# A change to a kernel

A Trainium2 kernel in raw Bass. Each change is traced through the code before it is run; then its result is given, and at the end why.

## The inputs

From the reference program:

~~~python
D_MODEL = 1024
BATCH = 1
SEQ = 256
DEPTH = 2
CHUNK = 64
N_BRANCH = 3
POOL_GROUPS = 4
POOL_GW = 128
POOL_W = POOL_GROUPS * POOL_GW
POOL_WINDOWS = (2, 4, 8, 16)
ML_HEADS = 4
ML_DH = 128
ML_W = ML_HEADS * ML_DH
CONV_W = 4
FOX_HEADS = 8
FOX_DH = 64
FOX_W = FOX_HEADS * FOX_DH
Q_BLOCK = 128
D_FF = 2816
N_EXPERTS = 8
TOP_K = 2
D_FF_EXPERT = 3584
MOE_BLOCK = 128
NORM_EPS = 1e-6
IN_SIZES = (POOL_W, ML_W, ML_W, ML_W, ML_W, ML_HEADS, ML_HEADS, FOX_W, FOX_W, FOX_W, FOX_HEADS, N_BRANCH * D_MODEL)
IN_W = sum(IN_SIZES)
N_DENSE = (DEPTH + 1) // 2
N_MOE = DEPTH // 2
DEPTH_2 = 1
HEAD_DIM = 64
RWKV_HEADS = 6
RWKV_W = RWKV_HEADS * HEAD_DIM
D_DECAY_LORA = 64
D_AAA_LORA = 64
D_GATE_LORA = 128
RWKV_SPLITS = (RWKV_W, RWKV_W, RWKV_W, D_DECAY_LORA, D_AAA_LORA, D_GATE_LORA)
RWKV_COLS = sum(RWKV_SPLITS)
GN_EPS = 64e-5
NSA_Q_HEADS = 6
NSA_KV_GROUPS = 2
NSA_Q_PER_KV = NSA_Q_HEADS // NSA_KV_GROUPS
NSA_W = NSA_Q_HEADS * HEAD_DIM
NSA_N_BRANCH = 3
CMP_LEN = 32
def setup_inputs(seed=0):
    out = dict(first_inputs(seed))
    for name, value in second_inputs(seed + 1).items():
        if name != "x":
            out[name + "_2"] = value
    return out
def setup_inputs(seed=0):
    import zlib
    import numpy as np
    out = dict(_drawn_inputs(seed))
    spreads = {}
    factors = {'ml_b_i': 64.0,
     'post_mix_norm_2': 3.577,
     'pre_ffn_norm_2': 3.566,
     'post_ffn_norm_2': 18.462,
     'rw_k_k_2': 27.071,
     'rw_k_a_2': 4.239,
     'rw_gn_w_2': 4.492,
     'rw_gn_b_2': 5.612,
     'cmp_pe_k_2': 64.0,
     'cmp_pe_v_2': 8.0,
     's5_lam_re_2': 64.0,
     's5_lam_im_2': 26.096,
     's5_log_dt_2': 27.136,
     's5_b_re_2': 37.088,
     's5_b_im_2': 36.808,
     's5_c_re_2': 35.6,
     's5_c_im_2': 36.2,
     'conv_b_2': 3.63,
     'ple_norm_2': 35.787}
    for name, (base, spread) in spreads.items():
        noise = np.random.default_rng([zlib.crc32(name.encode()), seed]).standard_normal(out[name].shape)
        drawn = base * np.exp(spread * noise) if base else spread * noise
        out[name] = __import__('jax').numpy.asarray(drawn.astype(out[name].dtype))
    for name, factor in factors.items():
        out[name] = (out[name] * factor).astype(out[name].dtype)
    return out
~~~

## The kernel

This version passes the check below. Parts that the changes do not touch are left out, as marked.

~~~python
from contextlib import ExitStack
import numpy as np
import concourse.bass as bass
from concourse import mybir
F32 = mybir.dt.float32
I32 = mybir.dt.int32
ALU = mybir.AluOpType
ACT = mybir.ActivationFunctionType
AX = mybir.AxisListType
P = 128
T = 256
TT = T // P
D = 1024
KD = D // P
SLOTS = 7
# ... lines 16 to 25 left out
N_EXPERTS, D_FFE = 8, 3584
# ... lines 27 to 29 left out
CHUNK = 64
GN_EPS = 64e-5
NSA_HEADS = 6
N_CMP, CMP_LEN, CMP_STRIDE = 15, 32, 16
# ... lines 34 to 38 left out
        self.sem, self.n = sem, 0
    def on(self, ins, by=1):
        ins.then_inc(self.sem, by)
        self.n += by
        return ins
class Engine:
    def __init__(self, eng, own):
        self.e, self.own = eng, Signal(own)
    def step(self, ins, signal=None):
        s = signal or self.own
        s.on(ins)
        self.e.wait_ge(s.sem, s.n)
    def wait(self, signal, n):
        self.e.wait_ge(signal.sem, n)
class Machine:
    def __init__(self, nc, a, ctx):
        self.nc, self.a, self.ctx = nc, a, ctx
        self.names = {}
        self.slots = SLOTS - 1
        sem = lambda name: ctx.enter_context(nc.semaphore(name))
# ... lines 59 to 65 stand in the diff
        self.plan, self.slot_of, self.load_no, self.last_use = [], [], [], []
        self.rotation, self.rotated = list(range(self.slots)), 0
        self.loads, self.newest = [0] * SLOTS, [None] * SLOTS
# ... lines 69 to 75 left out
    def sb(self, name, shape, dt=F32, ctx=None):
        self.made = self.names.get(name, 0)
        self.names[name] = self.made + 1
        name = f"{name}_{self.made}" if self.made else name
        return (ctx or self.ctx).enter_context(self.nc.sbuf_tensor(name, shape, dt))
    def signals(self, n):
        got = self.pools[self.turn][self.taken:self.taken + n]
        self.taken += n
        assert len(got) == n, "more semaphores than a pool has"
        return [Signal(s) for s in got]
    def sem(self):
        return self.signals(1)[0].sem
# ... lines 88 to 110 left out
        _, kt, n = self.plan[i]
# ... lines 112 to 131 left out
        ins = pe.matmul(out, lhsT, rhs, start=start, stop=stop, **kw)
# ... lines 133 to 155 left out
        for kind in (() if i else FOX_LEAD) + FOX_FIRST[i] + FOX_SECOND[i]:
# ... lines 157 to 164 left out
        for key, c in (("pool", C_POOL), ("mlq", C_MLQ), ("mlk", C_MLK), ("mlv", C_MLV), ("mlo", C_MLO),
                       ("fxq", C_FXQ), ("fxk", C_FXK), ("fxv", C_FXV)):
            m.add_slab((l, key), rows(w, c, 512), KD, 512)
        for kind, n in units_in_order():
# ... lines 169 to 188 left out
    for key, c, n in (("kv", C2_KC, 512), ("k", 384, 384), ("lora", C2_WL, 256), ("q", C2_Q, 384), ("kw", C2_KW, 274),
                      ("r", 0, 384), ("v", 768, 384), ("s5", C2_S5, 256)):
# ... lines 191 to 227 left out
def setup(m):
# ... lines 229 to 231 left out
    m.ident = m.sb("ident", [P, P])
# ... lines 233 to 247 left out
    with ExitStack() as ctx:
# ... lines 249 to 258 left out
        with nc.Block() as block:
            @block.sync
            def _(sp):
                for t in range(TT):
                    sp.dma_start(xin[:, t, :], a["x"][0, t * P:(t + 1) * P, :]).then_inc(m.load_in[5 * t], 16)
# ... lines 264 to 270 left out
            def _(g):
                k = Engine(g, chain.sem)
                k.step(g.memset(ptab, 0.0), consts)
                k.step(g.memset(m.ident[:], 0.0))
                k.step(g.affine_select(out=m.ident[:], in_=m.ident[:], compare_op=ALU.not_equal, fill=1.0, base=0,
                                       pattern=[[-1, P]], channel_multiplier=1), consts)
# ... lines 277 to 285 left out
                k.step(g.affine_select(out=x, in_=x, compare_op=ALU.is_ge, fill=0.0, base=0, pattern=[[-32, 4], [0, 64]],
                                       channel_multiplier=1))
                k.step(g.affine_select(out=x, in_=x, compare_op=ALU.is_ge, fill=0.0, base=31, pattern=[[32, 4], [0, 64]],
                                       channel_multiplier=-1))
                k.step(g.memset(m.onehot[:], 0.0))
                k.step(g.iota(iota_i[:], pattern=[[1, 16]], base=1, channel_multiplier=0))
                k.step(g.iota(m.dist[:, 0:128], pattern=[[-1, 128]], base=0, channel_multiplier=1,
                              allow_small_or_imprecise_dtypes=True))
                k.step(g.iota(m.dist[:, 128:384], pattern=[[-1, 256]], base=128, channel_multiplier=1,
                       allow_small_or_imprecise_dtypes=True))
                k.step(g.affine_select(out=m.pair_ones[0:64, :], in_=m.pair_ones[0:64, :], compare_op=ALU.is_ge, fill=0.0,
                                base=63, pattern=[[-1, P]], channel_multiplier=0))
                k.step(g.affine_select(out=m.pair_ones[64:128, :], in_=m.pair_ones[64:128, :], compare_op=ALU.is_ge, fill=0.0,
                                base=-64, pattern=[[1, P]], channel_multiplier=0))
                for x in (m.dist, m.cmask):
                    for c in (0, 256):
                        k.step(g.affine_select(out=x[:, c:c + P], in_=x[:, c:c + P], compare_op=ALU.is_ge, fill=BIG,
                                        base=0, pattern=[[-1, P]], channel_multiplier=1))
                for c in (0, 256):
                    k.step(g.affine_select(out=m.kmask[:, c:c + P], in_=m.kmask[:, c:c + P], compare_op=ALU.is_ge, fill=-BIG,
                                    base=0, pattern=[[1, P]], channel_multiplier=-1))
                k.step(g.affine_select(out=m.onehot[:], in_=m.onehot[:], compare_op=ALU.not_equal, fill=1.0, base=0,
                                pattern=[[-1, 8], [0, P]], channel_multiplier=1))
                k.step(g.affine_select(out=m.rowmod[:, 0:8], in_=m.rowmod[:, 0:8], compare_op=ALU.is_ge, fill=0.0, base=0,
                                       pattern=[[-16, 8]], channel_multiplier=1))
                k.step(g.affine_select(out=m.rowmod[:, 0:8], in_=m.rowmod[:, 0:8], compare_op=ALU.is_ge, fill=0.0, base=15,
                                       pattern=[[16, 8]], channel_multiplier=-1), consts)
            @block.tensor
            def _(pe):
                pe.wait_ge(consts.sem, 2)
                for t in range(TT):
                    pe.wait_ge(m.load_in[5 * t], 16)
# ... lines 318 to 322 left out
                pe.wait_ge(m.load_in[1], 16 * m.table_rows)
                t_done.on(pe.transpose(m.bank[0][:, 0:P], ptab[:, 0, :], m.ident[:]))
            @block.vector
            def _(v):
                k = Engine(v, v_done.sem)
# ... lines 328 to 339 left out
def load_table(m, act, t):
    r = 0
    for name, at, k in PARAM_ROWS[t]:
        act.dma_start(m.ptab[r:r + k, t, :], param_source(m.a, name, at, k)).then_inc(m.load_in[1], 16)
        r += k
    return len(PARAM_ROWS[t])
def load_rest(m, act):
    a = m.a
    for l in range(2):
        act.dma_start(m.small[0:4, l:l + 1], a["ml_b_i"][l:l + 1, :].rearrange("a h -> h a")).then_inc(m.load_in[0], 16)
        act.dma_start(m.small[0:4, 2 + l:3 + l], a["ml_b_f"][l:l + 1, :].rearrange("a h -> h a")).then_inc(m.load_in[0], 16)
        act.dma_start(m.small[0:8, 4 + l:5 + l], a["fox_b_f"][l:l + 1, :].rearrange("a h -> h a")).then_inc(m.load_in[0], 16)
    for t in range(1, 4):
        m.table_rows += load_table(m, act, t)
    act.dma_start(m.rbias[:], a["moe_b_router"][0:1, :].broadcast_to([P, 8])).then_inc(m.load_in[1], 16)
    act.wait_ge(m.load_in[0], 16 * 7)
def turn_rest(m, block):
    turned, = m.signals(1)
    @block.tensor
    def _(pe):
        pe.wait_ge(m.load_in[1], 16 * (m.table_rows + 1))
# ... lines 361 to 370 left out
def rmsnorm(m, src, dst, name, l=0, tmp=None, add_to=None, tiles=KD, width=D, extra=None):
    nc = m.nc
    with ExitStack() as ctx:
# ... lines 374 to 376 left out
        with nc.Block() as block:
# ... lines 378 to 392 left out
            def _(v):
                k_ = Engine(v, vchain.sem)
# ... lines 395 to 399 left out
                for k in range(tiles):
                    to = dst[:, k, :] if add_to is None else sq[:, k, :]
# ... lines 402 to 427 left out
    for j, (key, rhs, kt, outs) in enumerate(jobs):
# ... lines 429 to 458 left out
def first_projections(m, l, jobs, put, small_loads):
    nc = m.nc
    pairs = [(key, q, last) for key in jobs for q, last in ((0, False), (2, True))]
    with ExitStack() as ctx:
# ... lines 463 to 466 left out
        with nc.Block() as block:
# ... lines 468 to 489 left out
            def _(act):
# ... lines 491 to 493 left out
                act.activation(rstd[:], m.bank[7][:, 0:T // 4], ACT.Sqrt, scale=1.0 / D, bias=m.eps[:, 0:1]).then_inc(root_ready.sem, 1)
# ... lines 495 to 497 left out
            def _(v):
                k_ = Engine(v, vchain.sem)
# ... lines 500 to 563 left out
        kind, n = self.units[self.made]
# ... lines 565 to 592 left out
        kind, n = self.units[self.moved]
# ... lines 594 to 605 left out
def mixing(m, l):
    nc, a = m.nc, m.a
    m.ahead = 10 ** 6
    with ExitStack() as ctx:
        sb = lambda name, shape: m.sb(f"{name}_{l}", shape, ctx=ctx)
# ... lines 611 to 620 left out
        with ExitStack() as c2:
# ... lines 622 to 626 left out
            def small_loads(block):
                @block.scalar
                def _(act):
                    w = a["w_in"][l]
                    act.dma_start(wsm[:, :, 0:8], rows(w, C_MLI, 8)).then_inc(m.load_in[2], 16)
                    act.dma_start(wsm[:, :, 8:16], rows(w, C_FXF, 8)).then_inc(m.load_in[2], 16)
                    act.dma_start(wgrp[:], a["pool_w_grp"][l].rearrange("g c d -> c g d")).then_inc(m.load_in[2], 16)
                    act.wait_ge(m.load_in[2], 48 * (l + 1))
# ... lines 635 to 654 left out
def local_mixers(m, l, u, cs, dT, wgrp, wsm, y_pool, raw, qk, mv, mo, fq, gi, gf, ff):
    nc = m.nc
    with ExitStack() as ctx:
# ... lines 658 to 664 left out
        with nc.Block() as block:
# ... lines 666 to 698 left out
            def _(act):
                k = Engine(act, achain.sem)
# ... lines 701 to 722 left out
            def _(v):
                k = Engine(v, vchain.sem)
# ... lines 725 to 779 left out
def mlstm(m, l, ctx, qk, mv, mo, gi, gf, y_ml, fill):
    nc = m.nc
    sb = lambda name, shape: m.sb(f"{name}_{l}", shape, ctx=ctx)
# ... lines 783 to 794 left out
    with nc.Block() as block:
        @block.vector
        def _(v):
            k = Engine(v, vchain.sem)
# ... lines 799 to 805 left out
            def weigh(i):
                b = i % 2
                v.wait_ge(w_ready.sem, i + 1)
                v.wait_ge(qk_ready.sem, i + 1)
                k.step(v.scalar_tensor_tensor(out=Pm[:, b, :], in0=m.bank[2 + b][:, 0:384], scalar=ML_DH ** -0.5,
                                              in1=W[:, b, :], op0=ALU.mult, op1=ALU.mult), p_ready)
# ... lines 812 to 909 left out
def attention(m, name, ctx, heads, put, fill=None, early=None):
# ... lines 911 to 913 left out
    X = m.sb(f"X_{name}", [P, 2, 384], ctx=ctx)
# ... lines 915 to 917 left out
    sc_ready, vchain, s_ready, max_ready, x_ready, p_ready, pt_ready, pt_out, o_ready, o_out = m.signals(10)
# ... lines 919 to 923 left out
    with nc.Block() as block:
        @block.tensor
        def _(pe):
            def scores(i):
# ... lines 928 to 938 left out
                ins.then_inc(sc_ready.sem, 1)
# ... lines 940 to 942 left out
            for i in range(n):
# ... lines 944 to 953 left out
                pe.transpose(m.bank[2 + b][:, T:384], X[:, b, T:384], m.ident[:]).then_inc(pt_ready.sem, 1)
# ... lines 955 to 965 left out
        def _(v):
            k = Engine(v, vchain.sem)
            def soften(i):
                b = i % 2
                v.wait_ge(sc_ready.sem, i + 1)
# ... lines 971 to 1021 left out
class Early:
# ... lines 1023 to 1029 left out
    def weigh(self, g):
        k = Engine(g, self.chain.sem)
        merged, ml = (x[:, 0:4, :] for x in self.br)
        g.wait_ge(self.sig_ready.sem, 1)
        k.step(g.tensor_tensor(merged, merged, gate_of(self.gates, 0, 0), ALU.mult))
        g.wait_ge(self.sig_ready.sem, 2)
        k.step(g.tensor_tensor(ml, ml, gate_of(self.gates, 0, 1), ALU.mult))
        k.step(g.tensor_tensor(merged, merged, ml, ALU.add))
def merge(m, l, ctx, y_fox, gates, br):
# ... lines 1039 to 1041 left out
    with m.nc.Block() as block:
# ... lines 1043 to 1074 left out
        def _(v):
            k = Engine(v, vchain.sem)
# ... lines 1077 to 1099 left out
def gated_ffn(m, name, norm, l, keys, act_tile, act_tile_v, tail, extra_bufs, post=None, extra=None):
# ... lines 1101 to 1104 left out
    with ExitStack() as ctx:
# ... lines 1106 to 1113 left out
        with nc.Block() as block:
# ... lines 1115 to 1155 left out
            def _(act_e):
                k = Engine(act_e, achain.sem)
# ... lines 1158 to 1172 left out
            def _(v):
                k = Engine(v, vchain.sem)
# ... lines 1175 to 1239 left out
        for h, to in ((0, bufs[0][:, f % 2, :]), (1, bufs[1][:, 0, :])):
# ... lines 1241 to 1253 left out
CAP = 96
GRP = CAP // 32
N_EXTRA = 2 * T // (CAP + 1)
# ... lines 1257 to 1262 stand in the diff
    a = m.a
    for e in range(N_EXPERTS):
        for w, (b0, nb) in enumerate(waves(e)):
            for key, name in (("eg", "moe_w_gate"), ("eu", "moe_w_up")):
                for q in range(KD // 2):
                    src = a[name][0, e, q * 2 * P:(q + 1) * 2 * P, b0 * P:(b0 + nb) * P]
                    m.add_slab((key, e, w, q), src.rearrange("(k p) n -> p k n", p=P), 2, nb * P)
        for w, (b0, nb) in enumerate(waves(e)):
            for q in range(0, nb, 4):
                f, n = (b0 + q) * P, min(4, nb - q)
                m.add_slab(("ed", e, w, q // 4), a["moe_w_down"][0, e, f:f + n * P, :].rearrange("(k p) n -> p k n", p=P), n, D)
class Experts:
    def __init__(self, m, ctx):
        self.m = m
        sb = lambda name, shape, dt=F32: m.sb(f"moe_{name}", shape, dt, ctx=ctx)
        spare = m.ring[:, SLOTS - 1, :]
        self.h_tok = spare[:, 0:TT * D].rearrange("p (t n) -> p t n", t=TT)
        self.wd = spare[:, 2 * D:3 * D]
        self.some, self.most, self.hidden = (spare[:, 3 * D + i * T:3 * D + (i + 1) * T] for i in range(3))
        self.iota = sb("iota", [P, CAP])
        self.picked = spare[:, 2 * D:2 * D + GRP * T].rearrange("p (g n) -> p g n", g=GRP)
        self.token = spare[:, 2 * D + GRP * T:3 * D].rearrange("p (t n) -> p t n", t=TT)
        self.diag, self.part = sb("diag", [P, 32]), sb("part", [P, 1])
# ... lines 1286 to 1291 stand in the diff
        self.rowT = sb("rows", [8, 2, T])
        self.spread = sb("spread", [P, 2, N_EXPERTS + 1, T])
        self.steps = sb("steps", [1, 3 * N_STEPS + 1], I32)
        self.sel = sb("sel", [P, TT, CAP])
# ... lines 1296 to 1300 left out
        self.ye = sb("ye", [P, GRP, T])
# ... lines 1302 to 1306 left out
class Prepared:
    def __init__(self, m, ctx):
        self.m = m
        sb = lambda name, *shape: m.sb(f"prep_{name}", [P, *shape], ctx=ctx)[:]
# ... lines 1311 to 1315 left out
        spare = m.ring[:, SLOTS - 1, :]
# ... lines 1317 to 1326 left out
    def masks(self, g):
        k, blocks = Engine(g, self.gchain.sem), self.blocks
# ... lines 1329 to 1333 left out
        for i in range(7):
            w = 2 ** i
            x = blocks[:, i, :].rearrange("p (j w) -> p j w", w=w)
            k.step(g.affine_select(out=x, in_=x, compare_op=ALU.is_ge, fill=0.0, base=0,
                                   pattern=[[-w, P // w], [0, w]], channel_multiplier=1))
            k.step(g.affine_select(out=x, in_=x, compare_op=ALU.is_ge, fill=0.0, base=w - 1,
                                   pattern=[[w, P // w], [0, w]], channel_multiplier=-1))
        k.step(g.affine_select(out=self.up, in_=self.up, compare_op=ALU.is_gt, fill=0.0, base=0,
                               pattern=[[1, P]], channel_multiplier=-1))
        k.step(g.affine_select(out=self.upi, in_=self.upi, compare_op=ALU.is_ge, fill=0.0, base=0,
                               pattern=[[1, P]], channel_multiplier=-1))
        k.step(g.affine_select(out=self.low, in_=self.low, compare_op=ALU.is_gt, fill=0.0, base=0,
                               pattern=[[-1, P]], channel_multiplier=1))
# ... lines 1347 to 1358 left out
    def load(self, act):
        m, a = self.m, self.m.a
        act.dma_start(self.ldt, a["s5_log_dt_2"][0:1, :].broadcast_to([P, S5_G])).then_inc(m.load_in[6], 16)
        for i, x in enumerate(("re", "im")):
            b = a[f"s5_b_{x}_2"][0].rearrange("(t g) s c -> (g s) t c", g=2)
            c = a[f"s5_c_{x}_2"][0].rearrange("(h g) c s -> (g c) h s", h=2)
            for half in range(2):
                act.dma_start(self.Bn[i][:, :, half, :], b).then_inc(m.load_in[7], 16)
                act.dma_start(self.Cn[i][:, :, half, :], c).then_inc(m.load_in[7], 16)
    def scalar(self, act, part):
        m = self.m
        DT, MAG, TH, ABR, ABI, FR, FI, T0, T1, T2, T3, LR, LI = (self.pr[:, i, :] for i in range(13))
        if part == 0:
            act.wait_ge(m.load_in[6], 16)
# ... lines 1373 to 1381 left out
    def vector(self, v, part):
        m, NT, Bn, Bf, Cn, fib = self.m, self.NT, self.Bn, self.Bf, self.Cn, self.fib
        DT, MAG, TH, ABR, ABI, FR, FI, T0, T1, T2, T3, LR, LI = (self.pr[:, i, :] for i in range(13))
        k = Engine(v, self.vchain.sem)
# ... lines 1386 to 1414 left out
        v.wait_ge(m.load_in[7], 16 * 8)
# ... lines 1416 to 1438 left out
def route(m, x):
    nc, a = m.nc, m.a
    with ExitStack() as ctx:
        sb = lambda name, shape, dt=F32: m.sb(f"route_{name}", shape, dt, ctx=ctx)
# ... lines 1443 to 1448 left out
        with nc.Block() as block:
            @block.sync
            def _(sp):
                sp.dma_start(wr[:], a["moe_w_router"][0].rearrange("(k p) e -> p k e", p=P)).then_inc(m.load_in[3], 16)
                m.prefetch(sp)
            @block.gpsimd
            def _(g_):
                k = Engine(g_, gchain.sem)
                k.step(g_.memset(tri[:], 1.0))
                k.step(g_.affine_select(out=tri[:], in_=tri[:], compare_op=ALU.is_gt, fill=0.0, base=0,
                                        pattern=[[1, P]], channel_multiplier=-1))
                k.step(g_.iota(x.iota[:], pattern=[[1, CAP]], base=0, channel_multiplier=0,
                               allow_small_or_imprecise_dtypes=True), consts)
                k.step(g_.iota(x.slot[:], pattern=[[32, GRP]], base=0, channel_multiplier=1,
                               allow_small_or_imprecise_dtypes=True))
                for c in range(1, 4):
                    k.step(g_.tensor_scalar(x.slot[32 * c:32 * c + 32, :], x.slot[32 * c:32 * c + 32, :], -32.0 * c, None, ALU.add))
                for i in range(2):
                    k.step(g_.iota(x.ids[:, i, :], pattern=[[1, N_EXPERTS]], base=1 - i, channel_multiplier=0,
                                   allow_small_or_imprecise_dtypes=True))
# ... lines 1469 to 1472 left out
                k.step(g_.iota(x.stepf[:, 2 * N_STEPS + 1:3 * N_STEPS], pattern=[[0, N_EXTRA], [1, D_FFE // P]], base=0,
                               channel_multiplier=0, allow_small_or_imprecise_dtypes=True))
            @block.tensor
            def _(pe):
                pe.wait_ge(m.load_in[3], 16)
# ... lines 1478 to 1482 left out
                for j in range(TT * KD):
                    t, k = divmod(j, KD)
                    pe.transpose(m.bank[1 + j // 4][:, (j % 4) * P:(j % 4 + 1) * P], m.hT[:, k, t * P:(t + 1) * P],
                                 m.ident[:]).then_inc(hturn.sem, 1)
# ... lines 1487 to 1506 left out
            def _(v):
                k = Engine(v, vchain.sem)
# ... lines 1509 to 1537 left out
def experts(m, x, prep):
    nc = m.nc
    G, U, DN = m.bank[0:3], m.bank[3:6], m.bank[6:8]
    SC = [m.bank[i] for i in range(4)]
    chunk = lambda ap, cg, nb: ap.rearrange("p (b c r) -> p c b r", c=4, r=32)[:, cg]
    gath, he_ready, g_ready, sg_ready, u_ready, mul_done, at_ready, d_done, ye_ready, sc_ready, added, sel_ready, selT_ready, \
# ... lines 1544 to 1549 stand in the diff
    def count(eng):
        eng.wait_ge(steps_ready.sem, 1)
        return eng.value_load(x.steps[0:1, 3 * N_STEPS:3 * N_STEPS + 1], min_val=1, max_val=N_STEPS)
    half = GRP * 2
    with nc.Block() as block:
        @block.tensor
        def _(pe):
# ... lines 1557 to 1583 left out
            def contract(e, w):
                nb = waves(e)[w][1]
                for b in range(nb):
                    s = m.slab(pe, ("ed", e, w, b // 4))
                    for g in range(GRP):
                        for cg in range(4):
                            first, last = w == 0 and b == 0, w == 1 and b == nb - 1
                            end = last and g == GRP - 1 and cg == 3
                            m.mm(pe, DN[g // 2][32 * cg:32 * cg + 32, (g % 2) * T:(g % 2 + 1) * T], x.actT[w][:, g, b, :],
                                 s[:, b % 4, cg * T:(cg + 1) * T], first and g % 2 == 0, last, d_done if end else None,
# ... lines 1594 to 1602 stand in the diff
                            r = slice(32 * cg, 32 * cg + 32)
                            end = hf == 1 and g == GRP - 1 and cg == 3
                            m.mm(pe, SC[cg][:, hf * T:(hf + 1) * T], x.ye[r, g, hf * P:(hf + 1) * P], x.selT[r, g, :],
                                 g == 0, g == GRP - 1, sc_ready if end else None, skip_group_check=True)
# ... lines 1607 to 1612 left out
            for i, src in enumerate((x.pos, x.g)):
                for t in range(TT):
                    c = i * T + t * P
                    m.mm(pe, m.bank[6][0:8, c:c + P], src[:, t, :], m.ident[:], True, True,
# ... lines 1617 to 1624 stand in the diff
                    spread(0)
                expand("eu", e, 0, U, u_ready)
                if e == 0:
# ... lines 1628 to 1642 left out
                else:
                    pe.wait_ge(ye_ready.sem, 2 * e)
                pe.wait_ge(at_ready.sem, half * e + GRP)
                contract(e, 0)
                pe.wait_ge(mul_done.sem, half * e + half)
# ... lines 1648 to 1655 stand in the diff
            m.settle(pe, sc_ready)
            with pe.Fori(0, count(pe)) as i:
                pe.wait_ge(w_in.sem, i * 48 + 48)
# ... lines 1659 to 1668 left out
        def _(act):
# ... lines 1670 to 1675 left out
            act.wait_ge(rows_ready.sem, 1)
            act.activation(x.rowT[:], m.bank[6][0:8, :].rearrange("p (a n) -> p a n", a=2), ACT.Copy).then_inc(rows_out.sem, 1)
            for e in range(N_EXPERTS):
# ... lines 1679 to 1686 stand in the diff
                        act.wait_ge(mul_done.sem, half * e + GRP * w)
                    for g in range(GRP):
                        act.activation(x.sg[:, g, 0:32 * nb], G[g][:, 0:32 * nb], ACT.Silu).then_inc(sg_ready.sem, 1)
                    if e == 0:
                        spread_out(2 * w)
                        spread_out(2 * w + 1)
                if e == 1:
                    prep.load(act)
# ... lines 1695 to 1701 stand in the diff
                act.activation(x.most, m.bank[4][:, 0:T], ACT.Silu).then_inc(sig_ready.sem, 1)
        @block.vector
        def _(v):
            k = Engine(v, vchain.sem)
            def gathered(e):
# ... lines 1707 to 1713 left out
                ins.then_inc(he_ready.sem, 1)
            def located(e):
                v.wait_ge(gath.sem, e + 1)
                diag = x.diag[:].rearrange("p (g n) -> p g n", g=1).broadcast_to([P, GRP, 32])
                k.step(v.tensor_tensor(x.found[:], m.bank[4][:, 0:CAP].rearrange("p (g n) -> p g n", g=GRP), diag, ALU.mult))
                k.step(v.tensor_reduce(x.where[:], x.found[:], AX.X, ALU.add))
                v.tensor_scalar(x.index[:, e % 2, :], x.where[:].rearrange("p g a -> p (g a)"), x.part[:], None, ALU.add)\
# ... lines 1721 to 1734 stand in the diff
                ins.then_inc(added.sem, 1)
            def plan_steps():
                wide = lambda ap: ap.rearrange("p (a c) -> p a c", a=1).broadcast_to([1, N_EXTRA, N_EXPERTS])
                nf = D_FFE // P
                v.memset(x.rank[:], 1.0)
                k.step(v.tensor_scalar(x.active[:], x.count[:], float(CAP), None, ALU.is_gt))
                k.step(v.tensor_tensor_scan(x.rank[:], x.rank[:], x.active[:], 0.0, ALU.mult, ALU.add))
                jn = x.ids[:, 0, 0:N_EXTRA].rearrange("p (j a) -> p j a", a=1).broadcast_to([1, N_EXTRA, N_EXPERTS])
                k.step(v.tensor_tensor(x.eq[:], wide(x.rank[:]), jn, ALU.is_equal))
# ... lines 1744 to 1746 left out
                for i in range(2):
                    to = x.stepf[:, i * N_STEPS + 1:(i + 1) * N_STEPS].rearrange("p (j f) -> p j f", f=nf)
                    v.tensor_copy(to, x.job[:].rearrange("p (j a) -> p j a", a=1).broadcast_to([1, N_EXTRA, nf]))
                k.step(v.tensor_scalar(x.stepf[:, 3 * N_STEPS:], x.rank[:, N_EXPERTS - 1:], float(nf), 1.0, ALU.mult, ALU.add))
                v.tensor_copy(x.steps[:], x.stepf[:]).then_inc(steps_ready.sem, 1)
                v.tensor_scalar(x.spread[:, 0, N_EXPERTS, :], x.spread[:, 0, N_EXPERTS - 1, :], -1.0, float(2 * CAP - 1),
                                ALU.mult, ALU.add)
                v.tensor_copy(x.spread[:, 1, N_EXPERTS, :], x.spread[:, 1, N_EXPERTS - 1, :])
            k.step(v.tensor_reduce(x.diag[:], m.ident[:].rearrange("p (c n) -> p n c", c=4), AX.X, ALU.add))
            gathered(0)
            for e in range(N_EXPERTS):
                if e:
# ... lines 1759 to 1764 stand in the diff
                        v.wait_ge(at_ready.sem, half * e + GRP * w)
                    for g in range(GRP):
                        v.wait_ge(sg_ready.sem, half * e + GRP * w + g + 1)
                        v.tensor_tensor(x.act[:, g, 0:32 * nb], x.sg[:, g, 0:32 * nb], U[g][:, 0:32 * nb], ALU.mult)\
                            .then_inc(mul_done.sem, 1)
                    for g in range(GRP):
# ... lines 1771 to 1776 stand in the diff
                            ins = v.tensor_scalar(x.sel[:, t, :], x.iota[:], x.pos[:, t, e + 1:e + 2], None, ALU.is_equal)
# ... lines 1778 to 1791 stand in the diff
                v.scalar_tensor_tensor(out=x.some, in0=one(0), scalar=float(CAP), in1=one(1), op0=ALU.is_ge,
                                       op1=ALU.mult).then_inc(some_ready.sem, 1)
                v.wait_ge(pair_ready.sem, i + 1)
# ... lines 1795 to 1800 left out
                for q in range(4):
                    ins = v.tensor_tensor(m.xT[:, 2 * q:2 * q + 2, :], m.xT[:, 2 * q:2 * q + 2, :],
                                          m.bank[q][:].rearrange("p (c n) -> p c n", c=2), ALU.add)
# ... lines 1804 to 1811 stand in the diff
                          allow_small_or_imprecise_dtypes=True), token_ready)
            g.wait_ge(m.load_in[2], 16 * 7)
            for e in range(1, N_EXPERTS):
                g.wait_ge(index_ready.sem, e)
                g.wait_ge(he_ready.sem, e)
# ... lines 1817 to 1830 stand in the diff
                e = sp.value_load(x.steps[0:1, bass.ds(i + N_STEPS, 1)], min_val=0, max_val=N_EXPERTS - 1)
                f = sp.value_load(x.steps[0:1, bass.ds(i + 2 * N_STEPS, 1)], min_val=0, max_val=D_FFE // P - 1)
                sp.wait_ge(step_added.sem, i + 1)
                for to, w in ((wg, src[0]), (wu, src[1])):
                    sp.dma_start(to, w[:, bass.ds(e, 1), bass.ds(f, 1), :, :].rearrange("p a b k n -> p (a b k) n"))\
                        .then_inc(w_in.sem, 16)
                sp.dma_start(x.wd, down[:, bass.ds(e, 1), bass.ds(f, 1), :].rearrange("p a b n -> p (a b n)")).then_inc(w_in.sem, 16)
# ... lines 1838 to 1854 left out
class Second:
# ... lines 1856 to 1860 left out
        sb = lambda name, *shape: m.sb(f"sec_{name}", [P, *shape], ctx=ctx)[:]
# ... lines 1862 to 1878 left out
        for key, k in self.ORDER:
# ... lines 1880 to 1892 left out
    def project(self):
# ... lines 1894 to 1909 left out
        with ExitStack() as ctx:
# ... lines 1911 to 1922 left out
            moved = lambda eng, key, n: eng.wait_ge(rota.out.sem, at[key] + n)
            with m.nc.Block() as block:
                @block.tensor
                def _(pe):
# ... lines 1927 to 1974 left out
                    pe.wait_ge(m.load_in[8], 7 * 16)
# ... lines 1976 to 1984 left out
                    pe.transpose(m.bank[5][:, 0:64], hidT, m.ident[0:64, 0:64]).then_inc(hid_turned.sem, 1)
# ... lines 1986 to 2128 left out
                def _(v):
                    s = Engine(v, vchain.sem)
# ... lines 2131 to 2220 left out
                def _(g_):
                    c = Engine(g_, gchain.sem)
                    c.step(g_.iota(self.tcol, pattern=[[1, T]], base=0, channel_multiplier=0,
                                   allow_small_or_imprecise_dtypes=True))
                    c.step(g_.memset(swap, 0.0))
                    c.step(g_.memset(gsel, 0.0))
                    for base in (64, -64):
                        c.step(g_.affine_select(out=swap, in_=swap, compare_op=ALU.not_equal, fill=1.0, base=base,
                                                pattern=[[-1, P]], channel_multiplier=1))
                    x = gsel.rearrange("r (p b) (h n) -> r p b h n", p=3, h=2)
                    for p in range(3):
                        c.step(g_.affine_select(out=x[:, p], in_=x[:, p], compare_op=ALU.not_equal, fill=1.0, base=-6 * p,
                                                pattern=[[-1, 3], [-3, 2], [0, 64]], channel_multiplier=1))
# ... lines 2234 to 2257 left out
                def _(sp):
                    a = m.a
                    for i, x in enumerate("kv"):
                        sp.dma_start(self.w1[i], a[f"cmp_w1_{x}_2"][0].rearrange("(m p) h -> p m h", p=P)).then_inc(m.load_in[8], 16)
                        sp.dma_start(self.cw2[i], a[f"cmp_w2_{x}_2"][0]).then_inc(m.load_in[8], 16)
                    sp.dma_start(self.w2[0:64, :], a["rw_w2_2"][0]).then_inc(m.load_in[8], 16)
                    sp.dma_start(self.w2[64:128, :], a["rw_a2_2"][0]).then_inc(m.load_in[8], 16)
                    sp.dma_start(self.g2, a["rw_g2_2"][0]).then_inc(m.load_in[8], 16)
                    m.prefetch(sp)
            m.end_block()
    def attend(self):
# ... lines 2269 to 2273 left out
        LT, X, XT, PP = (slot(2, 768 * i, 12, CHUNK) for i in range(4))
        self.XT, self.LT, self.X, self.PP = XT, LT, X, PP
# ... lines 2276 to 2283 left out
        sb = lambda name, *shape: m.sb(f"sec_{name}", [P, *shape], ctx=self.ctx)[:]
        self.vt = sb("v_tok", TT, RW_W)
        with ExitStack() as ctx:
# ... lines 2287 to 2298 left out
            with m.nc.Block() as block:
# ... lines 2300 to 2423 left out
                def _(v):
                    k = Engine(v, vchain.sem)
# ... lines 2426 to 2429 left out
                    def soften(i):
                        b = i % 2
                        v.wait_ge(sc_ready.sem, i + 1)
# ... lines 2433 to 2539 left out
                def _(g):
                    k = Engine(g, gchain.sem)
# ... lines 2542 to 2568 left out
    def scan(self):
# ... lines 2570 to 2584 left out
        with ExitStack() as ctx:
# ... lines 2586 to 2596 left out
            with m.nc.Block() as block:
                @block.tensor
                def _(pe):
# ... lines 2600 to 2694 left out
                    pe.wait_ge(m.load_in[3], 32)
# ... lines 2696 to 2713 left out
                def _(v):
                    k = Engine(v, vchain.sem)
# ... lines 2716 to 2839 left out
                def _(sp):
                    sp.dma_start(self.wglu, m.a["s5_w_glu_2"][0].rearrange("(k p) n -> p k n", p=P)).then_inc(m.load_in[3], 16)
# ... lines 2842 to 2858 left out
        k.step(v.scalar_tensor_tensor(out=x, in0=t, scalar=-part, in1=x, op0=ALU.mult, op1=ALU.add))
    k.step(v.tensor_scalar(x, x, PI_INSIDE, -PI_INSIDE, ALU.min, ALU.max), signal)
def load_ple(m, block):
    @block.sync
    def _(sp):
        sp.dma_start(m.ple_in[:], m.a["p_2"][0, 0].rearrange("(t p) d -> p t d", p=P)).then_inc(m.load_in[4], 16)
def last_norms(m):
# ... lines 2866 to 2868 left out
    with ExitStack() as ctx:
        sb = lambda name, *shape: m.sb(f"ple_{name}", [P, *shape], ctx=ctx)
        pT, e, g, sq, y = sb("T", PLE // P, T), sb("e", KD, T), sb("gate", KD, T), sb("sq", KD, T), sb("y", TT, D)
# ... lines 2872 to 2874 left out
        with nc.Block() as block:
            @block.tensor
            def _(pe):
# ... lines 2878 to 2900 left out
                pe.wait_ge(m.load_in[4], 16)
# ... lines 2902 to 2935 left out
            def _(act):
# ... lines 2937 to 2940 left out
                act.activation(r1[:], m.bank[7][:, 0:T // 4], ACT.Sqrt, scale=1.0 / D, bias=m.eps[:, 0:1]).then_inc(root_ready.sem, 1)
# ... lines 2942 to 3028 left out
~~~

## The check

Each version is built for the chip and then run in the instruction-level simulator with its race detector on. The run must end, and the outputs must be finite and agree with the reference within bounds. A version can fail by a data race, a semaphore race, a deadlock, NaN or inf, wrong values, a read of memory that it has not written, or a refusal by the build. The simulator fills memory that was never written with NaN and refuses most reads of bytes that still belong to an earlier tile.

## Change 1, to the kernel above

~~~diff
--- before.py
+++ after.py
@@ -59,7 +59,7 @@
         self.slab_in = [sem(f"slab_in{i}") for i in range(SLOTS)]
         self.slabs_used = sem("slabs_used")
         self.load_in = [sem(f"load_in{i}") for i in range(9)]
-        self.pools = [[sem(f"phase{b}_{i}") for i in range(36)] for b in (0, 1)]
+        self.pools = [[sem(f"phase{b}_{i}") for i in range(58)] for b in (0, 1)]
         self.turn = 0
         self.taken = 0
         self.dirty = [0, 0]
@@ -1257,6 +1257,8 @@
 N_STEPS = 1 + N_EXTRA * (D_FFE // P)
 WAVES = ((0, 16), (16, 12))
 LAST_BLOCK = D_FFE // P - 1
+LAST = N_EXPERTS - 1
+NO_ROW = LAST * CAP
 def waves(e):
     return WAVES if e < N_EXPERTS - 1 else (WAVES[0], (16, 11))
 def plan_experts(m):
@@ -1286,6 +1288,13 @@
         self.found, self.where = sb("found", [P, GRP, 32]), sb("where", [P, GRP, 1])
         self.index = sb("index", [P, 2, GRP], mybir.dt.uint32)
         self.rows_of_h = m.nc.dram_tensor("h_rows", [4 * T, T], F32, kind="Internal").ap()
+        self.y_rows = m.nc.dram_tensor("y_rows", [NO_ROW + 1, D], F32, kind="Internal").ap()
+        self.zero, self.row0 = sb("zero", [P, D // P]), sb("row0", [P, 8])
+        self.key, self.held, self.best = (sb(n, [P, TT, 8]) for n in ("key", "held", "best"))
+        self.pair_g = sb("pair_g", [P, TT, 2])
+        self.pair_row = sb("pair_row", [P, TT, 2], mybir.dt.uint32)
+        self.both = sb("both", [P, TT, 2, 8])
+        self.second = spare[:, 2 * D:3 * D]
         self.slot = sb("slot", [P, GRP])
         self.pos, self.g = sb("pos", [P, TT, 8]), sb("g", [P, TT, 8])
         self.count = sb("count", [1, 8])
@@ -1544,6 +1553,7 @@
         rows_ready, rows_out, sp_ready, sp_out, vchain = m.signals(18)
     w_in, some_ready, pair_ready, sig_ready, hid_ready, down_done, step_added, steps_ready = m.signals(8)
     picked, index_ready, token_ready, pchain = m.signals(4)
+    written, zero_ready, zero_in, pairs_ready, brought, weighed = m.signals(6)
     prep.start()
     wg, wu = (buf[:].rearrange("p a b -> p (a b)")[:, 0:D].rearrange("p (k n) -> p k n", k=KD) for buf in (x.sg, x.act))
     a = m.a
@@ -1594,9 +1604,17 @@
                                  skip_group_check=True)
                     if b % 4 == 3 or b == nb - 1:
                         m.done_with_slab()
+            def bring():
+                pe.wait_ge(weighed.sem, 2)
+                for t in range(TT):
+                    for c in range(KD):
+                        ins = pe.transpose(SC[c // 2][:, c % 2 * T + t * P:c % 2 * T + (t + 1) * P],
+                                           x.h_tok[:, t, c * P:(c + 1) * P], m.ident[:])
+                sc_ready.on(ins)
             def scatter(e):
+                pe.wait_ge(added.sem, 1)
                 pe.wait_ge(ye_ready.sem, 2 * (e + 1))
-                pe.wait_ge(selT_ready.sem, e + 1)
+                pe.wait_ge(selT_ready.sem, 1)
                 for hf in range(2):
                     for g in range(GRP):
                         for cg in range(4):
@@ -1617,8 +1635,6 @@
                          rows_ready if i == 1 and t == 1 else None)
             for e in range(N_EXPERTS):
                 pe.wait_ge(he_ready.sem, e + 1)
-                if e >= 2:
-                    pe.wait_ge(added.sem, e - 1)
                 expand("eg", e, 0, G, g_ready)
                 if e == 0:
                     pe.wait_ge(rows_out.sem, 1)
@@ -1648,8 +1664,8 @@
                 pe.wait_ge(sg_ready.sem, half * e + half)
                 if e + 1 < N_EXPERTS:
                     locate(e + 1)
-                if e:
-                    scatter(e - 1)
+                if e == LAST:
+                    bring()
                 pe.wait_ge(at_ready.sem, half * e + half)
                 contract(e, 1)
             scatter(N_EXPERTS - 1)
@@ -1679,8 +1695,12 @@
                 if e:
                     act.wait_ge(d_done.sem, e)
                     if e >= 2:
-                        act.wait_ge(sc_ready.sem, e - 1)
+                        act.wait_ge(written.sem, 64 * (e - 1))
                     act.activation(x.ye[:, 0:2, :], DN[0][:].rearrange("p (g n) -> p g n", g=2), ACT.Copy).then_inc(ye_ready.sem, 1)
+                    act.wait_ge(ye_ready.sem, 2 * e)
+                    for cg in range(4):
+                        act.dma_start(x.y_rows[(e - 1) * CAP:e * CAP, cg * T:(cg + 1) * T].rearrange("(g r) n -> r g n", r=32),
+                                      x.ye[32 * cg:32 * cg + 32]).then_inc(written.sem, 16)
                 for w, (b0, nb) in enumerate(waves(e)):
                     act.wait_ge(g_ready.sem, 2 * e + w + 1)
                     if e or w:
@@ -1695,7 +1715,7 @@
                 if e in (2, 4):
                     prep.scalar(act, e // 2 - 1)
             act.wait_ge(d_done.sem, N_EXPERTS)
-            act.wait_ge(sc_ready.sem, N_EXPERTS - 1)
+            act.wait_ge(written.sem, 64 * LAST)
             act.activation(x.ye[:, 0:2, :], DN[0][:].rearrange("p (g n) -> p g n", g=2), ACT.Copy).then_inc(ye_ready.sem, 1)
             with act.Fori(0, count(act)) as i:
                 act.wait_ge(pair_ready.sem, i + 1)
@@ -1721,14 +1741,40 @@
                     .then_inc(index_ready.sem, 1)
             def combine(e):
                 v.wait_ge(d_done.sem, e + 1)
+                if e:
+                    v.wait_ge(written.sem, 64 * e)
                 v.tensor_copy(x.ye[:, 2, :], DN[1][:, 0:T]).then_inc(ye_ready.sem, 1)
+                if e < LAST:
+                    return
                 v.wait_ge(sp_out.sem, 4)
                 for g in range(GRP):
                     ins = v.scalar_tensor_tensor(out=x.selT[:, g, :], in0=x.spread[:, 0, e, :], scalar=x.slot[:, g:g + 1],
                                                  in1=x.spread[:, 1, e, :], op0=ALU.is_equal, op1=ALU.mult)
                 ins.then_inc(selT_ready.sem, 1)
-            def add(e):
-                v.wait_ge(sc_ready.sem, e + 1)
+            def find_pairs():
+                v.wait_ge(zero_ready.sem, 2)
+                v.tensor_scalar(x.held[:], x.pos[:], float(CAP), None, ALU.is_lt)
+                k.step(v.tensor_tensor(x.key[:], x.row0[:].rearrange("p (t e) -> p t e", t=1).broadcast_to([P, TT, 8]), x.pos[:],
+                                       ALU.subtract))
+                k.step(v.tensor_tensor(x.key[:], x.key[:], x.held[:], ALU.mult))
+                k.step(v.memset(x.key[:, :, LAST:LAST + 1], 0.0))
+                for t in range(TT):
+                    ins = v.max(x.best[:, t, :], x.key[:, t, :])
+                k.step(ins)
+                v.tensor_scalar(x.pair_row[:], x.best[:, :, 0:2], -1.0, float(NO_ROW), ALU.mult, ALU.add).then_inc(pairs_ready.sem, 1)
+                for t in range(TT):
+                    for j in range(2):
+                        ins = v.scalar_tensor_tensor(out=x.both[:, t, j, :], in0=x.key[:, t, :], scalar=x.best[:, t, j:j + 1],
+                                                     in1=x.g[:, t, :], op0=ALU.is_equal, op1=ALU.mult)
+                k.step(ins)
+                k.step(v.tensor_reduce(x.pair_g[:], x.both[:], AX.X, ALU.add))
+            def weigh(t):
+                v.wait_ge(brought.sem, 48 + 16 * t)
+                k.step(v.tensor_scalar(x.h_tok[:, t, :], x.h_tok[:, t, :], x.pair_g[:, t, 0:1], None, ALU.mult))
+                k.step(v.scalar_tensor_tensor(out=x.h_tok[:, t, :], in0=x.second, scalar=x.pair_g[:, t, 1:2], in1=x.h_tok[:, t, :],
+                                              op0=ALU.mult, op1=ALU.add), weighed)
+            def add(n):
+                v.wait_ge(sc_ready.sem, n)
                 for cg in range(4):
                     ins = v.tensor_tensor(m.xT[:, 2 * cg:2 * cg + 2, :], m.xT[:, 2 * cg:2 * cg + 2, :],
                                           SC[cg][:].rearrange("p (c n) -> p c n", c=2), ALU.add)
@@ -1759,6 +1805,7 @@
                     combine(e - 1)
                 if e == 1:
                     plan_steps()
+                    find_pairs()
                 for w, (b0, nb) in enumerate(waves(e)):
                     v.wait_ge(u_ready.sem, 2 * e + w + 1)
                     if e or w:
@@ -1771,6 +1818,8 @@
                         v.wait_ge(mul_done.sem, half * e + GRP * w + g + 1)
                         v.transpose(x.actT[w][:, g, 0:nb, :].rearrange("p b n -> p (b n)"), x.act[:, g, 0:32 * nb])\
                             .then_inc(at_ready.sem, 1)
+                    if e == LAST:
+                        weigh(w)
                     if w == 0 and e + 1 < N_EXPERTS:
                         v.wait_ge(gath.sem, e + 1)
                         for t in range(TT):
@@ -1778,14 +1827,14 @@
                         ins.then_inc(sel_ready.sem, 1)
                 if e + 1 < N_EXPERTS:
                     located(e + 1)
-                if e:
-                    add(e - 1)
+                if e == LAST:
+                    add(1)
                 if e + 1 < N_EXPERTS:
                     gathered(e + 1)
                 if e in (3, 5):
                     prep.vector(v, e // 2 - 1)
             combine(N_EXPERTS - 1)
-            add(N_EXPERTS - 1)
+            add(2)
             with v.Fori(0, count(v)) as i:
                 c = v.value_load(x.steps[0:1, bass.ds(i, 1)], min_val=0, max_val=N_EXPERTS)
                 one = lambda part: x.spread[:, part, bass.ds(c, 1), :].rearrange("p a n -> p (a n)")
@@ -1804,8 +1853,12 @@
                 ins.then_inc(step_added.sem, 1)
         @block.gpsimd
         def _(g):
+            w_ = Engine(g, pchain.sem)
+            w_.step(g.memset(x.zero[:], 0.0), zero_ready)
+            w_.step(g.iota(x.row0[:], pattern=[[-CAP, 8]], base=NO_ROW, channel_multiplier=0,
+                           allow_small_or_imprecise_dtypes=True), zero_ready)
             prep.masks(g)
-            k = Engine(g, pchain.sem)
+            k = w_
             for c in range(4):
                 k.step(g.memset(x.part[32 * c:32 * c + 32, :], float(c)))
             k.step(g.iota(x.token, pattern=[[4 * P, TT], [0, P]], base=0, channel_multiplier=4,
@@ -1817,14 +1870,26 @@
                 for j in range(GRP):
                     g.indirect_dma_start(x.picked[:, j, :], None, x.rows_of_h,
                                          bass.IndirectOffsetOnAxis(ap=x.index[:, e % 2, j:j + 1], axis=0)).then_inc(picked.sem, 16)
+            g.wait_ge(pairs_ready.sem, 1)
+            g.wait_ge(he_ready.sem, N_EXPERTS)
+            g.wait_ge(zero_in.sem, 16)
+            g.wait_ge(written.sem, 64 * LAST)
+            for t, j, to in ((0, 0, x.h_tok[:, 0, :]), (0, 1, x.second), (1, 0, x.h_tok[:, 1, :]), (1, 1, x.second)):
+                if t and j:
+                    g.wait_ge(weighed.sem, 1)
+                g.indirect_dma_start(to, None, x.y_rows, bass.IndirectOffsetOnAxis(ap=x.pair_row[:, t, j:j + 1], axis=0))\
+                    .then_inc(brought.sem, 16)
         @block.sync
         def _(sp):
             src = [a[f"moe_w_{n}"][0].rearrange("e (k p) (f n) -> p e f k n", p=P, n=P) for n in ("gate", "up")]
             down = a["moe_w_down"][0].rearrange("e (f p) n -> p e f n", p=P)
             sp.dma_start(x.rows_of_h.rearrange("(t p c) n -> p t (c n)", t=TT, c=4), x.h_tok).then_inc(m.load_in[2], 16)
+            sp.wait_ge(zero_ready.sem, 1)
+            sp.dma_start(x.y_rows[NO_ROW:NO_ROW + 1, :].rearrange("a (p n) -> (a p) n", p=P), x.zero[:]).then_inc(zero_in.sem, 16)
             m.issue(sp, m.number[("2", "kv")])
             m.clear_last(sp)
             sp.wait_ge(at_ready.sem, half * N_EXPERTS)
+            sp.wait_ge(weighed.sem, 2)
             sp.wait_ge(prep.masks_done.sem, 1)
             sp.sem_inc(step_added.sem, 1)
             with sp.Fori(0, count(sp)) as i:
~~~

### Trace

**Step 1. Hunks in order.**
- Pools: 36 → 58 semaphores each.
- Constants: `LAST`=7, `NO_ROW`=672.
- `Experts`: DRAM `y_rows` [673,1024], ten small SBUF tiles, `second` = spare[2D:3D].
- `m.signals(6)`: `written`, `zero_ready`, `zero_in`, `pairs_ready`, `brought`, `weighed`.
- PE: new `bring()` on banks 0-3. `scatter` runs only for expert 7, with waits `added`≥1 and `selT_ready`≥1. The `added` wait before `expand("eg")` is removed.
- ACT: `ye` is stored to `y_rows` by four DMAs per expert, and its waits move from `sc_ready` to `written`.
- DVE: `combine` returns early for e<7; `find_pairs`, `weigh` and `add(1)`/`add(2)` are added.
- Pool: `zero`, `row0` and four indirect gathers.
- SP: zero row store and a wait on `weighed`.

**Step 2. Semaphores and space.** Experts takes 18+8+4+6 = 36, plus any taken by `prep.start()`, against 58. The pools hold 116, with 7+1+9 visible besides, below the 256 on the core, of which some are reserved. New tiles are 8+8+48+4+4+32 = 104 words, 416 bytes per partition before padding. The SBUF total cannot be formed.

**Step 3. Store of `ye`.** At e=1 ACT copies `ye[:,0:2]`, then waits `ye_ready`≥2. DVE contributes the other increment in `combine(0)`. Could DVE's next increment stand in for a missing one? `combine(1)` needs `d_done`≥2, which needs ACT's Silu of expert 1, issued after this wait. So at value 2e both copies are done. Four DMAs then raise `written` by 64. At e=4 ACT waits 192 before overwriting, and DVE's `combine(3)` waits 192 too. The next four DMAs cannot be issued before DVE's copy, so 192 counts full completions only. At the end both wait 448 = 64·7. The DMA shapes agree: [32,3,256] on each side.

**Step 4. Layout.** `ye[32cg+r, g, n]` is slot 32g+r, column 256cg+n, which is how `scatter` reads it. The DRAM row is 96(e-1)+32g+r, matching CAP·e+pos.

**Step 5. `find_pairs`.** `row0[e]` = 672-96e, so key = 672-96e-pos. It is 672 for e=0,pos=0 and 1 for e=6,pos=95, so every held key is positive. Row = 672-key gives 0 to 671, and an absent pair gives 672, the zero row. `v.max` reads 8 values and writes 8. For best=0 the equality sums several gates, but multiplies the zero row. Does an unchosen expert carry pos≥CAP? The route lines are left out. `sel` compares pos with 0..95, so an unchosen pos inside that range would already gather wrong tokens; a negative one would break `held`. The `tri` mask is an exclusive prefix, with which an added large value fits, but that is not shown. Steps between dependent operations: key, key, memset, max, both, reduce are all stepped. `held` lacks its own step, but the later stepped key instruction lies between it and its reader. `row0` is covered by `zero_ready`≥2.

**Step 6. The wait lost from `combine(0)`.** Before, `sp_out`≥4 stood ahead of `plan_steps()`, which reads `spread[:,0,7,:]`, written by ACT. Now `combine(0)` returns earlier. Is anything else ordering it? DVE has `d_done`≥1, so PE finished `contract(0,1)`. G and U occupy banks 0-5 during expert 0, so the spreads, 4096 columns in four parts, can only pass through banks 6-7, which `contract(0,0)` overwrites. For that to be clean PE must wait for the last spread copy, in the e==0 branch opposite `pe.wait_ge(ye_ready.sem, 2 * e)`. Those lines are left out; the bank reuse implies `sp_out`=4 before `d_done`=1. The order is then transitive.

**Step 7. Removed `added` and `sc_ready` waits.** G reuse: PE's `sg_ready`≥half·e+half. U reuse: `at_ready`≥half·e+half before `contract(e,1)` implies all multiplies. Bank 4 after `locate`: `gathered(e+1)` follows `located(e+1)` on DVE, and PE waits `he_ready`≥e+2. May `gathered(e+1)` overwrite the expert input while PE still expands wave 1? `located(e+1)` waits `gath`≥e+2, raised by `locate(e+1)`, issued after those expansions. `actT` reuse: `combine` waits `d_done`. All covered.

**Step 8. Gathers.** Pool waits `he_ready`≥8, so `picked` and `token`, which `second` overlays, are done (`gathered(7)` follows `located(7)`). `h_tok`'s own dump is complete by `load_in[2]`≥112. `zero_in`≥16 and `written`≥448 cover all rows. Three DMAs are issued, then `weighed`≥1. `weigh(0)` waits 48, exactly the three issued; `weigh(1)` waits 64. The fourth overwrites `second` only after `weigh(0)` read it. No cycle: `written` 448 comes from ACT's start of iteration 7, which needs `contract(6,1)`, the earlier stores and DVE's copy in `combine(6)`, none of which waits for these gathers.

**Step 9. Prepared's use of the spare slot.** `prep.load` at e=1 may fill the dead `h_tok` area. `prep.vector` last runs at e=5, before `gathered(7)` at e=6, so its temporaries are finished. Whether a lasting result sits there is not printed.

**Step 10. `bring` and banks 0-3.** `weighed`≥2 follows DVE's waits on all wave-1 multiplies, freeing bank 3; `sg_ready`≥48 frees 0-2. Transposes land at SC[c//2], offset (c%2)·256+128t, as `add` reads. `sc_ready` becomes 1 and `add(1)` runs; `scatter(7)` waits `added`≥1, and `sc_ready` 2 frees `add(2)`. `weigh(1)` precedes nothing that PE owes it, so `bring` does not hang. PE completes matmuls in order, so one increment on the last transpose suffices.

**Step 11. Step loop.** SP loads `wd` over `second` only after `weighed`≥2, and `sg`/`act` after `at_ready`≥48. `spread[:,·,8]` is untouched by the change.

**Step 12. Weighing.** No printed line gives a fault. The riskiest new access is the gather into `h_tok` and `second`, closed by `g.wait_ge(he_ready.sem, N_EXPERTS)` and the `weighed` wait. Residual doubt lies in the unseen spread wait, the value of an unchosen pos, and the unseen spare layout. The version is expected to pass.

Verdict before the run: it passes the check (chance of passing: 77 in 100).

### Result

The version passed the check.

## Why change 1 passed

A near version failed with a semaphore race:

~~~text
SemaphoreRace: PE (I-12976) waits for semaphore $116 load_in8 >= 112, which can be met by SP (I-13600) (incremented it to 32), SP (I-13601) (incremented it to 48), SP (I-13602) (incremented it to 64), SP (I-13603) (incremented it to 80), SP (I-13604) (incremented it to 96), SP (I-13605) (incremented it to 112) and also by SP (I-13601) (incremented it to 48), SP (I-13602) (incremented it to 64), SP (I-13603) (incremented it to 80), SP (I-13604) (incremented it to 96), SP (I-13605) (incremented it to 112), SP (I-13606) (incremented it to 128): on hardware the wait may pass after either.
~~~

From that version to this one (the hunks that bear on the fault; 2 others are left out):

~~~diff
--- before.py
+++ after.py
@@ -1554,5 +1554,5 @@
     w_in, some_ready, pair_ready, sig_ready, hid_ready, down_done, step_added, steps_ready = m.signals(8)
     picked, index_ready, token_ready, pchain = m.signals(4)
-    written, zero_ready, pairs_ready, brought, weighed = m.signals(5)
+    written, zero_ready, zero_in, pairs_ready, brought, weighed = m.signals(6)
     prep.start()
     wg, wu = (buf[:].rearrange("p a b -> p (a b)")[:, 0:D].rearrange("p (k n) -> p k n", k=KD) for buf in (x.sg, x.act))
@@ -1872,5 +1873,5 @@
             g.wait_ge(pairs_ready.sem, 1)
             g.wait_ge(he_ready.sem, N_EXPERTS)
-            g.wait_ge(m.load_in[8], 16)
+            g.wait_ge(zero_in.sem, 16)
             g.wait_ge(written.sem, 64 * LAST)
             for t, j, to in ((0, 0, x.h_tok[:, 0, :]), (0, 1, x.second), (1, 0, x.h_tok[:, 1, :]), (1, 1, x.second)):
@@ -1885,5 +1886,5 @@
             sp.dma_start(x.rows_of_h.rearrange("(t p c) n -> p t (c n)", t=TT, c=4), x.h_tok).then_inc(m.load_in[2], 16)
             sp.wait_ge(zero_ready.sem, 1)
-            sp.dma_start(x.y_rows[NO_ROW:NO_ROW + 1, :].rearrange("a (p n) -> (a p) n", p=P), x.zero[:]).then_inc(m.load_in[8], 16)
+            sp.dma_start(x.y_rows[NO_ROW:NO_ROW + 1, :].rearrange("a (p n) -> (a p) n", p=P), x.zero[:]).then_inc(zero_in.sem, 16)
             m.issue(sp, m.number[("2", "kv")])
             m.clear_last(sp)
~~~

The easiest place to break is the completion count of the new zero-row store. This version gives it its own pool semaphore: the store ends in `.then_inc(zero_in.sem, 16)` and the Pool queue waits `g.wait_ge(zero_in.sem, 16)`.

The near version put that DMA on `m.load_in[8]`. `project` already uses that counter: SP issues two loads for each of "kv" plus three more, seven in all, and PE waits `pe.wait_ge(m.load_in[8], 7 * 16)`, which is 112. With the zero row's 16 already counted, the seven loads run from 32 to 128, as the message lists for SP (I-13600) to SP (I-13606). So 112 is reached with six of the seven loads, and PE (I-12976) may pass before the remaining one has landed.

The rule comes from the message and is supported by the Trainium skill's DMA page: a wait must stand for the full count of the DMAs it covers, because DMAs in flight on one semaphore can fill each other's count. With `zero_in`, 16 can come only from the zero-row store, and `load_in[8]` keeps exactly seven increments before the wait for 112. The simulator ran this version clean; a chip run is not run.

The trace in hindsight. The forecast was right. Step 8 decided the gathers: it pairs `zero_in`≥16 and `written`≥448 with all rows. It did not say why the store needs its own semaphore, and step 12 named the gather as the riskiest access, leaving out the counter that the near version broke.

Step 1 is false: "ten small SBUF tiles". The constructor adds eight: `zero`, `row0`, `key`, `held`, `best`, `pair_g`, `pair_row`, `both`. Step 2's 104 words already count those eight.

Steps 5, 6 and 9 rested on left-out lines: the `pos` of an unchosen expert, PE's wait on `sp_out`, and the spare slot's layout. The pass settles these doubts for the check's run only.

To carry over. When a change adds a DMA, list every other increment and every fixed-count wait on the semaphore it signals, later phases included; a persistent counter such as `load_in[8]` with a wait for `7 * 16` cannot take an eighth increment before that wait, unless it is ordered after the seven that the wait counts.
